# A change to a kernel

A Trainium2 kernel in Tile for eight cores. Each change is traced through the code before it is run; then its result is given, and at the end why.

## The reference

~~~python
import jax, jax.numpy as jnp
from jax import lax
import numpy as np
D_MODEL = 1024
BATCH = 1
SEQ = 2048
DEPTH = 1
POOL_WINDOWS = (2, 4, 8, 16)
POOL_GROUPS = len(POOL_WINDOWS)
POOL_GROUP_DIM = D_MODEL // 8
POOL_WIDTH = POOL_GROUPS * POOL_GROUP_DIM
HGRN_HEAD_DIM = 128
HGRN_HEADS = D_MODEL // HGRN_HEAD_DIM
HGRN_WIDTH = HGRN_HEADS * HGRN_HEAD_DIM
CHUNK = 64
NORM_EPS = 1e-6
IN_SIZES = (POOL_WIDTH, POOL_WIDTH, HGRN_WIDTH, HGRN_WIDTH, HGRN_WIDTH, HGRN_WIDTH, D_MODEL, D_MODEL)
IN_WIDTH = sum(IN_SIZES)
kernel_name = "hybrid_pool_hgrn2_gated_block"
def rms_norm(x, g):
    xf = x.astype(jnp.float32)
    y = xf * lax.rsqrt(jnp.mean(xf * xf, axis=-1, keepdims=True) + NORM_EPS)
    return (y * g.astype(jnp.float32)).astype(x.dtype)
def multiscale_pool(u):
    b, s, _ = u.shape
    uf = u.astype(jnp.float32)
    csum = lax.cumsum(uf, axis=1)
    pos = jnp.arange(s, dtype=jnp.float32) + 1.0
    outs = []
    for gi, w in enumerate(POOL_WINDOWS):
        sl = slice(gi * POOL_GROUP_DIM, (gi + 1) * POOL_GROUP_DIM)
        cg = csum[:, :, sl]
        prev = jnp.pad(cg, ((0, 0), (w, 0), (0, 0)))[:, :s]
        count = jnp.minimum(pos, float(w))[None, :, None]
        outs.append((cg - prev) / count - uf[:, :, sl])
    return jnp.stack(outs, axis=2)
def _hgrn2_chunk_step(state, inp):
    q, k, v, logf = inp
    cum = jnp.cumsum(logf, axis=2)
    o_inter = jnp.einsum('bhtk,bhkv->bhtv', q * jnp.exp(cum), state)
    c = q.shape[2]
    causal = jnp.tril(jnp.ones((c, c), dtype=bool))[:, :, None]
    diff = cum[:, :, :, None, :] - cum[:, :, None, :, :]
    decay = jnp.where(causal, jnp.exp(jnp.minimum(diff, 0.0)), 0.0)
    scores = jnp.sum(q[:, :, :, None, :] * k[:, :, None, :, :] * decay, axis=-1)
    o = o_inter + jnp.einsum('bhts,bhsv->bhtv', scores, v)
    last = cum[:, :, -1:, :]
    new_state = (jnp.exp(last[:, :, 0, :])[..., None] * state
                 + jnp.einsum('bhsk,bhsv->bhkv', k * jnp.exp(last - cum), v))
    return new_state, o
def hgrn2(q, k, v, logf):
    b, s, h, dk = q.shape
    n = s // CHUNK
    def to_chunks(t):
        return t.reshape(b, n, CHUNK, h, t.shape[-1]).transpose(1, 0, 3, 2, 4)
    state0 = jnp.zeros((b, h, dk, v.shape[-1]), jnp.float32)
    _, o = lax.scan(_hgrn2_chunk_step, state0,
                    (to_chunks(q), to_chunks(k), to_chunks(v), to_chunks(logf)))
    return o.transpose(1, 0, 3, 2, 4).reshape(b, s, h, v.shape[-1])
def setup_float32(seed: int = 0) -> dict:
    key = jax.random.key(0)
    ks = jax.random.split(key, 16)
    L, D = DEPTH, D_MODEL
    nrm = jax.random.normal
    return {
        "x": nrm(ks[0], (BATCH, SEQ, D), jnp.float32),
        "c": nrm(ks[1], (BATCH, D), jnp.float32),
        "w_ada": nrm(ks[2], (L, D, 3 * D), jnp.float32) * (0.5 * D ** -0.5),
        "b_ada": nrm(ks[3], (L, 3 * D), jnp.float32) * 0.02,
        "g_pre": 1.0 + 0.02 * nrm(ks[4], (L, D), jnp.float32),
        "g_post": 1.0 + 0.02 * nrm(ks[5], (L, D), jnp.float32),
        "w_in": nrm(ks[6], (L, D, IN_WIDTH), jnp.float32) * D ** -0.5,
        "pool_w": nrm(ks[7], (L, POOL_GROUPS, POOL_GROUP_DIM, POOL_GROUP_DIM), jnp.float32) * POOL_GROUP_DIM ** -0.5,
        "pool_scale": 1.0 + 0.02 * nrm(ks[8], (L, POOL_WIDTH), jnp.float32),
        "lb_logits": nrm(ks[9], (L, HGRN_WIDTH), jnp.float32),
        "hgrn_norm_g": 1.0 + 0.02 * nrm(ks[10], (L, HGRN_HEAD_DIM), jnp.float32),
        "w_pool_o": nrm(ks[11], (L, POOL_WIDTH, D), jnp.float32) * POOL_WIDTH ** -0.5,
        "w_hgrn_o": nrm(ks[12], (L, HGRN_WIDTH, D), jnp.float32) * HGRN_WIDTH ** -0.5,
        "w_out": nrm(ks[13], (L, D, D), jnp.float32) * D ** -0.5,
    }
def reference_float32(x, c, w_ada, b_ada, g_pre, g_post, w_in, pool_w, pool_scale, lb_logits,
              hgrn_norm_g, w_pool_o, w_hgrn_o, w_out):
    b, s, d = x.shape
    p = jax.nn.softmax(lb_logits.astype(jnp.float32), axis=0)
    lower_bounds = jnp.cumsum(p, axis=0) - p[0:1]
    split_idx = np.cumsum(IN_SIZES)[:-1].tolist()
    c_act = jax.nn.silu(c)
    for l in range(DEPTH):
        ada = c_act @ w_ada[l] + b_ada[l]
        shift, scale, gate = jnp.split(ada[:, None, :], 3, axis=-1)
        h = rms_norm(x, g_pre[l]) * (1.0 + scale) + shift
        (pv, pg, hq, hf, hi, hg, mg_pool, mg_hgrn) = jnp.split(h @ w_in[l], split_idx, axis=-1)
        pooled = multiscale_pool(pv)
        pooled = jnp.einsum('bsgc,gcd->bsgd', pooled, pool_w[l].astype(jnp.float32))
        pooled = pooled.reshape(b, s, POOL_WIDTH) * pool_scale[l]
        branch_a = (pooled.astype(x.dtype) * jax.nn.silu(pg)) @ w_pool_o[l]
        shp = (b, s, HGRN_HEADS, HGRN_HEAD_DIM)
        lb = jnp.clip(lower_bounds[l], 0.0, 1.0).reshape(HGRN_HEADS, HGRN_HEAD_DIM)
        zf = hf.astype(jnp.float32).reshape(shp)
        f = lb + (1.0 - lb) * jax.nn.sigmoid(zf)
        logf = jnp.log(jnp.maximum(f, 1e-30))
        k = 1.0 - f
        q = jax.nn.silu(hq.astype(jnp.float32)).reshape(shp)
        v = hi.astype(jnp.float32).reshape(shp)
        o = hgrn2(q, k, v, logf)
        o = rms_norm(o, hgrn_norm_g[l]).astype(x.dtype).reshape(b, s, HGRN_WIDTH)
        branch_b = (o * jax.nn.silu(hg)) @ w_hgrn_o[l]
        merged = jax.nn.sigmoid(mg_pool) * branch_a + jax.nn.sigmoid(mg_hgrn) * branch_b
        y = merged @ w_out[l]
        x = x + gate * rms_norm(y, g_post[l])
    return x
_drawn_inputs = setup_float32
def setup_float32(seed=0):
    import zlib
    import numpy as np
    out = dict(_drawn_inputs(seed))
    spreads = {}
    factors = {'g_pre': 6.838, 'g_post': 22.411, 'pool_scale': 26.62, 'hgrn_norm_g': 64.0}
    for name, (base, spread) in spreads.items():
        noise = np.random.default_rng([zlib.crc32(name.encode()), seed]).standard_normal(out[name].shape)
        drawn = base * np.exp(spread * noise) if base else spread * noise
        out[name] = __import__('jax').numpy.asarray(drawn.astype(out[name].dtype))
    for name, factor in factors.items():
        out[name] = (out[name] * factor).astype(out[name].dtype)
    return out
def setup_inputs():
    return {k: jnp.asarray(v).astype(jnp.bfloat16) for k, v in setup_float32(0).items()}
def reference(**inputs):
    out = reference_float32(**{k: v.astype(jnp.float32) for k, v in inputs.items()})
    return jax.tree.map(lambda v: v.astype(jnp.bfloat16), out)
~~~

## The kernel

This version passes the check below. Parts that the changes do not touch are left out, as marked.

~~~python
import ml_dtypes
import numpy as np
import concourse.bass as bass
from concourse import mybir
from concourse.libnrt import PhysicalAddress, get_dma_mask_from_physical, logical_to_physical_core_id
BF = mybir.dt.bfloat16
F32 = mybir.dt.float32
U8 = mybir.dt.uint8
ACT = mybir.ActivationFunctionType
OP = mybir.AluOpType
NCORE = 8
D = 1024
KT = 8
P = 128
HALF = 1024
HALO = 16
EPS = 1e-6
WINDOWS = (2, 4, 8, 16)
MASKED = (1, 2, 4, 8)
def input_shard_spec():
    m = ("core_a", "core_b", "hbm")
    return {"w_ada": (None, m, None), "c": (None, m)}
def _level_masks():
    out = np.zeros((P, len(MASKED), 8, 64), np.uint8)
    s = np.arange(P)[:, None]
    r = np.arange(64)[None, :]
    for i, b in enumerate(MASKED):
        t = (r // b) * 2 * b + b + r % b
        m = (s // (2 * b) == t // (2 * b)) & (s % (2 * b) < b)
        out[:, i, :, :] = m[:, None, :]
    return out.reshape(P, -1)
def _same_token(m, dtype):
    i = np.arange(P)
    return (i[:, None] % m == i[None, :] % m).astype(dtype)
def _core_table():
    tab = np.zeros((NCORE, 4 * HALO + 2), np.float32)
    for r in range(NCORE):
        pos = r * P + np.arange(HALO) + 1.0
        for g, w in enumerate(WINDOWS):
            tab[r, g * HALO : (g + 1) * HALO] = 1.0 / np.minimum(pos, w)
        tab[r, 64] = 0.0 if r == 0 else 1.0
        tab[r, 65] = 1.0
    return tab
def kernel(tc, ins, outs):
    nc = tc.nc
    V, S, G, T = nc.vector, nc.scalar, nc.gpsimd, nc.tensor
# ... lines 47 to 54 left out
    with contextlib.ExitStack() as es:
        cst = es.enter_context(tc.sbuf_pool(name="cst", bufs=1))
        wp = es.enter_context(tc.sbuf_pool(name="wp", bufs=1))
        hp = es.enter_context(tc.sbuf_pool(name="hp", bufs=1))
        wk = es.enter_context(tc.sbuf_pool(name="wk", bufs=2))
# ... lines 60 to 62 left out
        po = es.enter_context(tc.psum_pool(name="po", bufs=1))
        hand = {mybir.EngineType.PE, mybir.EngineType.SP, mybir.EngineType.Activation}
        start = contextlib.ExitStack()
        start.enter_context(tc.manual_schedule(engines=hand | {mybir.EngineType.Pool, mybir.EngineType.DVE}))
        x = ins["x"]
        w_in = ins["w_in"]
        xo = cst.tile([P, 2, D], BF, name="xo")
        xh = cst.tile([2 * HALO, D], BF, name="xh")
        crow = cst.tile([1, P], BF, name="crow")
        rows = cst.tile([48, P], BF, name="rows")
        ident = cst.tile([P, P], BF, name="ident")
        masks = cst.tile([P, 4, 512], U8, name="masks")
        tab = cst.tile([P, 66], F32, name="tab")
        mhalf = cst.tile([P, 8], F32, name="mhalf")
        epsb = cst.tile([P, 1], F32, name="epsb")
        pair = cst.tile([P, P], BF, name="pair")
        quad = cst.tile([P, P], F32, name="quad")
        gp4 = cst.tile([P, 256], BF, name="gp4")
        gp2 = cst.tile([P, 512], BF, name="gp2")
        wada = wp.tile([P, 3 * D], BF, name="wada", tag="w8", bufs=6)
        wh = wp.tile([P, KT, 4, P], BF, name="wh")
        wmg = [wp.tile([P, KT, 512], BF, name=f"wmg{i}", tag="w8", bufs=6) for i in range(4)]
        wpv = wp.tile([P, KT, 512], BF, name="wpv", tag="w8", bufs=6)
        wpg = wp.tile([P, KT, 512], BF, name="wpg", tag="w8", bufs=6)
        poolw = wp.tile([P, 4, P], BF, name="poolw")
        wpo = wp.tile([P, 4, D], BF, name="wpo", tag="w8", bufs=6)
        hall = [hp.tile([P, NCORE, KT, P], BF, name=f"hall{h}", tag="h16", bufs=2) for h in range(2)]
        dma = nc.sync.dma_start
        gdma = nc.gpsimd.dma_start
        def after(inst, on):
            tc.add_manual_dep(
                inst.ins,
                on.ins.name,
                mybir.DependencyInfo(mybir.DependencyClass.Sync, mybir.DependencyReason.DATA),
                reason="load order",
            )
            return inst
        def wcols(lo, n):
            return w_in[0, :, lo : lo + n].rearrange("(k p) n -> p k n", p=P)
        def load_wh(j, lo=0, hi=KT):
            src = w_in[0, lo * P : hi * P, bass.ds(pid * P + 1024 * (j + 1), P)]
            return dma(out=wh[:, lo:hi, j, :], in_=src.rearrange("(k p) n -> p k n", p=P))
        nc.scalar.dma_start(out=ident[:], in_=ident_d[:, :])
        dma(out=crow[:], in_=ins["c"][:, :])
        for i in range(2):
            dma(out=wada[:, i * D : (i + 1) * D], in_=ins["w_ada"][0, :, i * D : (i + 1) * D])
        dma(out=xo[:, 0, :], in_=x[0, bass.ds(pid * P, P), :])
        dma(out=xo[:, 1, :], in_=x[0, bass.ds(pid * P + HALF, P), :])
        dma(out=xh[0:HALO, :], in_=x[0, bass.ds((pid * P + 2 * HALF - HALO) % (2 * HALF), HALO), :])
        dma(out=xh[HALO:, :], in_=x[0, bass.ds(pid * P + HALF - HALO, HALO), :])
        load_wh(1, 0, 4)
        G.memset(mhalf[:], -0.5)
# ... lines 115 to 118 left out
        gdma(out=rows[20:21, :], in_=ins["hgrn_norm_g"][:, :])
        gdma(out=rows[21:45, :], in_=ins["b_ada"].rearrange("a (k p) -> (a k) p", p=P))
        ada_own = [cst.tile([P, n], F32, name=f"ada_own{n}") for n in (16, 8)]
        adac = [cst.tile([P, NCORE, n], F32, name=f"adac{n}") for n in (16, 8)]
        hts2 = hp.tile([P, 2, KT, P], BF, name="hts2")
        hts = [hts2[:, h] for h in range(2)]
        hpl = hp.tile([P, KT, 2 * P + 2 * HALO], BF, name="hpl")
        hth = hpl[:, :, 2 * P :]
        og = [hp.tile([P, NCORE, P], BF, name=f"og{h}") for h in range(2)]
        ogr = [hp.tile([P, NCORE, P], BF, name=f"ogr{h}") for h in range(2)]
        ces = contextlib.ExitStack()
        coll = ces.enter_context(
            tc.collective(
                replica_groups=[list(range(NCORE))],
                shared_outs=[adac[0][:], adac[1][:], hall[0][:], hall[1][:], ogr[0][:], ogr[1][:]],
                sems=8,
            )
        )
        sem = coll.sems
        srcs = [xo[:, 0, :], xo[:, 1, :], xh[:]]
        ss = cst.tile([P, 4], F32, name="ss")
        rs = cst.tile([P, 3], F32, name="rs")
        xp = {}
        def square(i):
            n = P if i < 2 else 2 * HALO
            sq = wk.tile([P, D], BF, name="sq", tag="tmp", bufs=4)
            if i == 0:
                S.activation(sq[:, 0:512], srcs[0][:, 0:512], ACT.Square, scale=1.0 / 32, accum_out=ss[:, 0:1])
                V.tensor_tensor_reduce(
                    sq[:, 512:], srcs[0][:, 512:], srcs[0][:, 512:], 1.0 / D, 0.0, OP.mult, OP.add, accum_out=ss[:, 3:4]
                )
                return
            S.activation(sq[0:n, :], srcs[i], ACT.Square, scale=1.0 / 32, accum_out=ss[0:n, i : i + 1])
        def rstd(i):
            if i == 0:
                V.scalar_tensor_tensor(rs[:, 0:1], ss[:, 0:1], EPS, ss[:, 3:4], OP.add, OP.add)
            else:
                V.tensor_scalar_add(rs[:, i : i + 1], ss[:, i : i + 1], EPS)
            G.tensor_tensor(rs[:, i : i + 1], rs[:, i : i + 1], mhalf[:, 0:1], OP.pow)
        dg = {}
        def diag(i):
            n = P if i < 2 else 2 * HALO
            dg[i] = cst.tile([P, 2, n], BF, name=f"dg{i}")
            V.tensor_scalar(dg[i][0:n, 0, :], ident[0:n, 0:n], rs[0:n, i : i + 1], None, OP.mult)
            V.scalar_tensor_tensor(dg[i][0:n, 1, :], ident[0:n, 0:n], rs[0:n, i : i + 1], dg[i][0:n, 0, :], OP.mult, OP.subtract)
        def normed(i):
            n = P if i < 2 else 2 * HALO
            groups = ((0, 1), (2, 3), (4, 6), (5, 7)) if i == 0 else ((0, 1, 4, 6), (2, 3, 5, 7))
            pools = (ptr, ptr, pmm, pmm) if i == 0 else (psc, psc) if i == 1 else (ptr, ptr)
            tags = {id(ptr): "tr", id(pmm): "mm", id(psc): "sc"}
            for p0 in range(0, len(groups), 2):
                ts = [pools[p0 + q].tile([P, 4, n], F32, name="xp", tag=tags[id(pools[p0 + q])]) for q in range(2)]
                for q in range(2):
                    for m, k in enumerate(groups[p0 + q]):
                        xp[i, k] = ts[q][:, m, :]
                        for e in range(2):
                            T.matmul(xp[i, k], srcs[i][0:n, k * P : (k + 1) * P], dg[i][0:n, e, :], start=e == 0, stop=e == 1)
        def modulate(i, ks):
            dst = hts[i] if i < 2 else hth
            for k in ks:
                src = xp[i, k]
                if k in (2, 3, 5, 7):
                    S.activation(dst[:, k, :], src, ACT.Identity, bias=sh[:, k : k + 1], scale=am[:, k : k + 1])
                else:
                    V.tensor_scalar(dst[:, k, :], src, am[:, k : k + 1], sh[:, k : k + 1], OP.mult, OP.add)
        def spread(h, part, sg_):
            inc = coll.remote_dma_broadcast_einops(hall[h][:, :, part, :], hts[h][:, part, :], remote_sem=sg_, repeat="R p k f -> S p R k f")
            coll.wait_inc(sg_, inc, acquire=[hall[h][:, :, part, :]])
        wz = gp2
        V.memset(wz[:], 0.0)
        wt = po.tile([P, 512], F32, name="wt", tag="o")
        def spin(n, m=512):
            for _ in range(n):
                T.matmul(wt[:, 0:m], wz[:, 0:P], wz[:, 0:m], start=True, stop=True)
        V.memset(ss[:], 1.0)
        spin(5)
        ccp = ptr.tile([P, 2], BF, name="ccp", tag="tr")
        T.transpose(ccp[:, 0:1], crow[:], ident[0:1, 0:1])
        spin(3)
        spin(1, P)
        ccol = cst.tile([P, 1], F32, name="ccol")
        V.tensor_copy(ccol[:], ccp[:, 0:1])
        csig = cst.tile([P, 1], F32, name="csig")
        S.activation(csig[:], ccol[:], ACT.Sigmoid)
        cact = cst.tile([P, 1], BF, name="cact")
        V.tensor_mul(cact[:], ccol[:], csig[:])
        adap = psc.tile([P, 24], F32, name="adap", tag="sc")
        def ada_part(i, adap):
            lo, n = ((0, 16), (16, 8))[i]
            for j in range(lo, lo + n):
                T.matmul(adap[:, j : j + 1], wada[:, j * P : (j + 1) * P], cact[:], start=True, stop=True)
            return V.tensor_copy(ada_own[i][:], adap[:, lo : lo + n])
        def ada_share(i):
            inc = coll.remote_dma_broadcast_einops(adac[i][:], ada_own[i][:], remote_sem=sem[(0, 7)[i]], repeat="R p j -> S p R j")
            coll.wait_inc(sem[(0, 7)[i]], inc, acquire=[adac[i][:]])
        ada_done = ada_part(0, adap)
        ada_share(0)
        square(0)
        square(1)
        for i in range(2):
            after(dma(out=wmg[0][:, :, i * 256 : (i + 1) * 256], in_=wcols(5120 + 256 * i, 256)), ada_done)
        load_wh(1, 4, 8)
        colp = pmm.tile([P, 48], BF, name="colp", tag="mm")
        T.transpose(colp[:, 0:45], rows[0:45, :], ident[0:45, 0:45])
        cols = cst.tile([P, 48], F32, name="cols")
        gb1 = cst.tile([P, 8], F32, name="gb1")
        rstd(0)
        V.tensor_copy(cols[:, 0:45], colp[:, 0:45])
        V.scalar_tensor_tensor(gb1[:], cols[:, 29:37], 1.0, cols[:, 0:8], OP.add, OP.mult)
        spin(4)
        diag(0)
        normed(0)
        adaf = cst.tile([P, 24], F32, name="adaf")
        V.tensor_reduce(adaf[:, 0:16], adac[0][:].rearrange("p r j -> p j r"), op=OP.add, axis=mybir.AxisListType.X)
        am = cst.tile([P, 8], F32, name="am")
        sh = cst.tile([P, 8], F32, name="sh")
        V.tensor_mul(am[:], adaf[:, 8:16], cols[:, 0:8])
        V.tensor_add(am[:], am[:], gb1[:])
        V.tensor_add(sh[:], adaf[:, 0:8], cols[:, 21:29])
        rstd(1)
        modulate(0, range(0, 4))
        spread(0, slice(0, 4), sem[1])
        modulate(0, range(4, 6))
        spread(0, slice(4, 6), sem[5])
        modulate(0, range(6, 8))
        spread(0, slice(6, 8), sem[6])
        mark = cst.tile([P, 1], BF, name="mark")
        begun = V.tensor_copy(mark[:], hts[0][:, 7, 0:1])
        after(load_wh(0), begun)
        load_wh(2)
        load_wh(3)
        dma(out=wada[:, 2 * D :], in_=ins["w_ada"][0, :, 2 * D :])
        diag(1)
        gates = hp.tile([P, 16, 2, P], BF, name="gates")
        halves = {}
        def gate_half(h, ms):
            if ms[0] == 0:
                halves[h] = pmm.tile([P, 4, P], F32, name="mg", tag="mm")
            for i in ms:
                for k in range(KT):
                    T.matmul(halves[h][:, i, :], wmg[0][:, k, i * P : (i + 1) * P], hts[h][:, k, :], start=k == 0, stop=k == KT - 1)
            if ms[-1] == 3:
                S.activation(gates[:, 0:4, h, :], halves[h][:], ACT.Sigmoid)
        def gate_group(i, j):
            mg = pmm.tile([P, 2, 2, P], F32, name="mg", tag="mm")
            for m in range(2):
                for k in range(KT):
                    T.matmul(mg[:, m], wmg[i][:, k, (2 * j + m) * P : (2 * j + m + 1) * P], hts2[:, :, k, :], start=k == 0, stop=k == KT - 1)
            lo = 4 * i + 2 * j
            S.activation(gates[:, lo : lo + 2], mg[:], ACT.Sigmoid)
# ... lines 269 to 272 left out
        gate_half(0, range(2, 4))
        gate_half(1, range(4))
        rstd(2)
        diag(2)
        normed(2)
        modulate(2, range(8))
        dma(out=masks[:], in_=mask_d[:, :].rearrange("p (l n) -> p l n", l=4))
        dma(out=tab[:], in_=tab_d[bass.ds(pid, 1), :].partition_broadcast(P))
        hold = cst.tile([P, 1], BF, name="hold")
        for h in range(2):
            V.tensor_copy(hpl[:, :, h * P : (h + 1) * P], hts[h])
        held = G.tensor_copy(hold[:], hth[:, 0, 0:1])
        spread(1, slice(0, KT), sem[2])
        after(dma(out=wpv[:], in_=wcols(0, 512)), held)
        dma(out=wmg[1][:], in_=wcols(5632, 512))
# ... lines 288 to 295 left out
        gpb = cst.tile([P, D], BF, name="gpb")
        def gate_vector(gpr):
            for n in range(2):
                gpp = pmm.tile([P, 512], F32, name="gpp", tag="mm")
                for k in range(4):
                    T.matmul(gpp[:, k * P : (k + 1) * P], gpr[:, 4 * n + k, :], ident[:], start=True, stop=True)
                S.copy(gpb[:, n * 512 : (n + 1) * 512], gpp[:])
                S.copy(gp2[64 * n : 64 * n + 64, :], gpp[64 * n : 64 * n + 64, :])
        class Head:
            pass
        CL = 2
        def chunks(tl, n):
            return tl[:, n * 512 : (n + 1) * 512].rearrange("p (g t c) -> p g c t", t=P, c=CL)
        def by_group(ps):
            return ps[:].rearrange("p (g c) t -> p g c t", c=CL)
        def chunk(tl, cc):
            return tl[:].rearrange("p (g t c) -> p g t c", t=P, c=CL)[:, cc // CL, :, cc % CL]
        def head_tiles(h):
            s = Head()
            s.h = h
            s.zf = {}
            s.q0 = wk.tile([P, HALF], BF, name="q0")
            s.qs = wk.tile([P, HALF], BF, name="qs")
            s.ks = wk.tile([P, HALF], BF, name="ks")
            s.ff = wk.tile([P, HALF], F32, name="ff")
            s.fb = wk.tile([P, HALF], BF, name="fb")
            s.vt = wk.tile([P, 8, P], BF, name="vt")
            s.sg = wk.tile([P, 8, P], BF, name="sg")
            return s
        def zf_part(s, n, ks):
            if ks[0] == 0:
                s.zf[n] = pmm.tile([P, 4, P], F32, name="zf", tag="mm")
            for k in ks:
                T.matmul(s.zf[n][:], wh[:, k, 1, :], hall[s.h][:, 4 * n : 4 * n + 4, k, :], start=k == 0, stop=k == KT - 1)
        def zf_group(s, n, ks=range(KT)):
            zf_part(s, n, ks)
# ... lines 332 to 337 left out
            if n == 1:
# ... lines 339 to 341 left out
                while b <= P:
                    tv = s.tf[-1][:].rearrange("p (n two c) -> p n two c", two=2, c=CL)
                    tn = wk.tile([P, HALF // b], F32, name=f"t{b}", bufs=1)
                    G.tensor_tensor(tn[:].rearrange("p (n c) -> p n c", c=CL), tv[:, :, 0, :], tv[:, :, 1, :], OP.mult)
                    s.tf.append(tn)
                    b *= 2
        def zq_group(s, n):
            zq = pmm.tile([P, 4, P], F32, name="zq", tag="mm")
            for k in range(KT):
                T.matmul(zq[:], wh[:, k, 0, :], hall[s.h][:, 4 * n : 4 * n + 4, k, :], start=k == 0, stop=k == KT - 1)
            sgq = wk.tile([P, 4, P], F32, name="sgq", tag="tmp", bufs=4)
            S.activation(sgq[:], zq[:], ACT.Sigmoid)
            V.tensor_mul(chunks(s.q0, n), by_group(zq), by_group(sgq))
            if n == 1:
                V.tensor_mul(s.qs[:], s.q0[:], s.fb[:])
        def zv_group(s, c2):
            zv = pmm.tile([P, 2, 256], F32, name="zv", tag="mm")
            for j in range(2):
                for k in range(KT):
                    T.matmul(zv[:, j, :], hall[s.h][:, 2 * c2 + j, k, :], wh[:, k, 2:4, :], start=k == 0, stop=k == KT - 1)
            S.copy(s.vt[:, 2 * c2 : 2 * c2 + 2, :], zv[:, :, 0:P])
            sgg = wk.tile([P, 2, P], F32, name="sgg")
            S.activation(sgg[:], zv[:, :, P:], ACT.Sigmoid)
            zg = wk.tile([P, 2, P], F32, name="zg")
            S.copy(zg[:], zv[:, :, P:])
            G.tensor_mul(s.sg[:, 2 * c2 : 2 * c2 + 2, :], zg[:], sgg[:])
        carry = [None]
        def attention(s):
            h = s.h
            sc = wk.tile([P, 8, P], BF, name="sc")
            scf = sc[:].rearrange("p c t -> p (c t)")
            for n in range(2):
                p0 = psc.tile([P, 4, P], F32, name="p0", tag="sc")
                for c in range(4):
                    T.matmul(p0[:, c, :], chunk(s.ks, 4 * n + c), chunk(s.q0, 4 * n + c), start=True, stop=True)
                V.tensor_mul(sc[:, 4 * n : 4 * n + 4, :], p0[:], ident[:].unsqueeze(1).to_broadcast([P, 4, P]))
            yield
            b = 1
            li = 0
            while b <= 64:
                m = P // (2 * b)
                mm = m * 8 // CL
                pl = psc.tile([P, 8, 64], F32, name="pl", tag="sc")
                for c in range(8):
                    qv = chunk(s.qs, c).rearrange("p (n two b) -> p n two b", two=2, b=b)[:, :, 1, :]
                    T.matmul(pl[:, c, :], chunk(s.ks, c), qv, start=True, stop=True)
                if b < 64:
                    tb = wk.tile([P, HALF // (2 * b)], BF, name=f"tb{2 * b}", bufs=1)
# ... lines 390 to 396 left out
                if b <= 8:
                    dst = scf.rearrange("p (n two b) -> p n two b", two=2, b=b)[:, :, 1, :]
                    plv = pl[:].rearrange("p c (n b) -> p (c n) b", b=b)
                    V.copy_predicated(dst, masks[:, li, :].rearrange("p (n b) -> p n b", b=b), plv)
                else:
                    for i in range(m):
                        lo = 2 * b * i
                        S.copy(sc[lo : lo + b, :, lo + b : lo + 2 * b], pl[lo : lo + b, :, b * i : b * i + b])
                b *= 2
                li += 1
                yield
            kp = ptr.tile([P, 8, P], BF, name="kp", tag="tr")
            for c in range(8):
                T.transpose(kp[:, c, :], chunk(s.ks, c), ident[:])
            kt = wk.tile([P, 8, P], BF, name="kt", bufs=1)
            S.copy(kt[:], kp[:])
            yield
            sb = wk.tile([P, 8, P], BF, name="sb", bufs=1)
            last = s.tf[-1]
            for n in range(2):
                ds = ptr.tile([P, 4, P], F32, name="ds", tag="tr")
                for c in range(4):
                    T.matmul(ds[:, c, :], kt[:, 4 * n + c, :], s.vt[:, 4 * n + c, :], start=True, stop=True)
                for c in range(4):
# ... lines 421 to 423 left out
                    sf = wk.tile([P, P], F32, name="sf", bufs=4)
# ... lines 425 to 430 left out
            so = cst.tile([P, 8], F32, name=f"so{h}")
            yield
            for n in range(2):
                op = (po if n == 0 else ptr).tile([P, 4, P], F32, name="op", tag="o" if n == 0 else "tr")
# ... lines 435 to 440 left out
                osq = wk.tile([P, 4, P], BF, name="osq", tag="tmp", bufs=4)
# ... lines 442 to 445 left out
                G.tensor_scalar_add(so[:, sn], so[:, sn], EPS)
                G.tensor_tensor(so[:, sn], so[:, sn], mhalf[:, 0:4], OP.pow)
                yield
                yield
                on = wk.tile([P, 4, P], F32, name="on", tag="tmp", bufs=4)
# ... lines 451 to 453 left out
            if h == 0:
                ada_share(1)
            inc = coll.remote_dma_broadcast_einops(ogr[h][:], og[h][:], remote_sem=sem[3 + h], rearrange="R p S v -> S p R v")
            coll.wait_inc(sem[3 + h], inc, acquire=[ogr[h][:]])
        pa = hp.tile([P, 4, 2 * P], BF, name="pa")
        seg = HALO + P
        pst = {}
        def pool_v(g):
            w = WINDOWS[g]
            pv = pmm.tile([P, 512], F32, name="pv", tag="mm")
            gs = slice(g * P, (g + 1) * P)
            for k in range(KT):
                T.matmul(pv[:, 0 : 2 * P + 2 * HALO], wpv[:, k, gs], hpl[:, k, :], start=k == 0, stop=k == KT - 1)
            u = wk.tile([P, 2, seg], F32, name="u")
            V.tensor_copy(u[:, :, HALO:], pv[:, 0:256].rearrange("p (h t) -> p h t", h=2))
            V.tensor_mul(
                u[:, :, 0:HALO],
                pv[:, 256 : 256 + 2 * HALO].rearrange("p (h t) -> p h t", h=2),
                tab[:, 64:66].unsqueeze(2).to_broadcast([P, 2, HALO]),
            )
            cur = u
            st = 1
            while st < w:
                nx = wk.tile([P, 2, seg], F32, name=f"ws{st}", tag="ws")
                lo = 2 * st - 1
                V.tensor_tensor(nx[:, :, lo:], cur[:, :, lo:], cur[:, :, lo - st : seg - st], OP.add)
                cur = nx
                st *= 2
            pl_ = wk.tile([P, 1, HALO], F32, name="pl_")
            V.tensor_tensor(pl_[:, 0, 0:HALO], cur[:, 0, HALO : 2 * HALO], tab[:, g * HALO : (g + 1) * HALO], OP.mult)
            pb = wk.tile([P, 2, P], BF, name="pb")
            V.scalar_tensor_tensor(pb[:], cur[:, :, HALO:], 1.0 / w, u[:, :, HALO:], OP.mult, OP.subtract)
            V.tensor_sub(pb[:, 0, 0:HALO], pl_[:, 0, 0:HALO], u[:, 0, HALO : 2 * HALO])
            pst[g] = pb
        def pool_g(g):
            gs = slice(g * P, (g + 1) * P)
            pg = pmm.tile([P, 2, P], F32, name="pg", tag="mm")
            for k in range(KT):
                T.matmul(pg[:], wpg[:, k, gs], hts2[:, :, k, :], start=k == 0, stop=k == KT - 1)
            sp = wk.tile([P, 2, P], F32, name="sp")
            S.activation(sp[:], pg[:], ACT.Sigmoid)
            V.tensor_mul(sp[:], sp[:], pg[:])
            pst[g] = (pst[g], sp)
        def pool_p(g):
            pb, sp = pst[g]
            pp = ptr.tile([P, 2, P], F32, name="pp", tag="tr")
            T.matmul(pp[:], poolw[:, g, :], pb[:], start=True, stop=True)
            V.scalar_tensor_tensor(pa[:, g, :], pp[:].rearrange("p h t -> p (h t)"), cols[:, 16 + g : 17 + g], sp[:].rearrange("p h t -> p (h t)"), OP.mult, OP.mult)
        ma = hp.tile([P, 8, 2, P], BF, name="ma")
        def branch_a(j):
            ba = pmm.tile([P, 4, P], F32, name="ba", tag="mm")
            for m in range(4):
                for g in range(4):
                    T.matmul(ba[:, m, :], wpo[:, g, (4 * j + m) * P : (4 * j + m + 1) * P], pa[:, g, 0:P], start=g == 0, stop=g == 3)
            V.tensor_mul(ma[:, 4 * j : 4 * j + 4, 0, :], ba[:], gates[:, 4 * j : 4 * j + 4, 0, :])
        bas = {}
        def branch_a2(i):
            for n in range(2):
                bas[i, n] = (pmm if i else ptr).tile([P, 4, 64], F32, name="ba2", tag="mm" if i else "tr")
                for m in range(4):
                    for g in range(4):
                        T.matmul(
                            bas[i, n][:, m, :],
                            wpo[:, g, (4 * n + m) * P : (4 * n + m + 1) * P],
                            pa[:, g, P + 64 * i : P + 64 * i + 64],
                            start=g == 0,
                            stop=g == 3,
                        )
        def gated(i, n):
            ts = slice(64 * i, 64 * i + 64)
            cs = slice(4 * n, 4 * n + 4)
            V.tensor_mul(ma[:, cs, 1, ts], bas[i, n][:], gates[:, cs, 1, ts])
        mbs, ots, yps = {}, {}, {}
        def o_in(h):
            gp_ = ptr.tile([P, 8, P], BF, name="gp_", tag="tr")
            for k in range(KT):
                T.transpose(gp_[:, k, :], ogr[h][:, k, :], ident[:])
            ots[h] = wk.tile([P, 8, P], BF, name="ot", tag="omt", bufs=2)
            S.activation(ots[h][:], gp_[:], ACT.Copy, scale=cols[:, 20:21])
            mbs[h] = wk.tile([P, 8, P], BF, name="mb", tag="q0")
        gens = []
        def tick():
            for g in list(reversed(gens)):
                try:
                    next(g)
                except StopIteration:
                    gens.remove(g)
# ... lines 541 to 566 left out
        ada_part(1, psc.tile([P, 24], F32, name="adap", tag="sc"))
        who = hp.tile([P, KT, D], BF, name="who", tag="h16", bufs=2)
        wout = hp.tile([P, KT, D], BF, name="wout", tag="h16", bufs=2)
        dma(out=who[:], in_=ins["w_hgrn_o"][0].rearrange("(k p) n -> p k n", p=P))
        dma(out=wout[:], in_=ins["w_out"][0].rearrange("(k p) n -> p k n", p=P))
        dma(out=pair[:], in_=pair_d[:, :])
        dma(out=quad[:], in_=quad_d[:, :])
        def gate_project():
            gp = cst.tile([P, 8], BF, name="gp")
            V.tensor_reduce(adaf[:, 16:24], adac[1][:].rearrange("p r j -> p j r"), op=OP.add, axis=mybir.AxisListType.X)
            V.tensor_add(adaf[:, 16:24], adaf[:, 16:24], cols[:, 37:45])
            V.tensor_mul(gp[:], adaf[:, 16:24], cols[:, 8:16])
            gpr = wk.tile([P, 8, P], BF, name="gpr", tag="tmp", bufs=4)
            V.tensor_copy(gpr[:], gp[:].unsqueeze(2).to_broadcast([P, 8, P]))
            gate_vector(gpr)
        for step in "V0 m10 G0 V1 m11 P0 G1 V2 m20 P1 G2 V3 m21 P2 G3 m30 O0 P3 m31".split():
            a = int(step[1])
            if step == "m30":
                gate_project()
            if step[0] == "V":
                pool_v(a)
            elif step[0] == "G":
                pool_g(a)
            elif step[0] == "P":
                pool_p(a)
                continue
            elif step[0] == "O":
                o_in(a)
                continue
            else:
                gate_group(a, int(step[2]))
            tick()
        while gens:
            tick()
        late.close()
        es.enter_context(tc.manual_schedule(engines=hand | {mybir.EngineType.DVE}))
        colq = [512 * (e % 2) + 256 * (e // 2) for e in range(4)]
        S.activation(hold[:], gates[:, 15, 1, 0:1], ACT.Sqrt)
# ... lines 605 to 609 left out
        outb = [
            wk.tile([P, D], BF, name="outb0", tag="qs"),
            wk.tile([P, 512], BF, name="outb1", tag="ks"),
            wk.tile([P, 256], BF, name="outb2", tag="fb"),
            wk.tile([P, 256], BF, name="outb3", tag="vt"),
        ]
        recv = [[wp.tile([P, 4, D], BF, name=f"recv{h}{j}", tag="w8", bufs=6) for j in range(2)] for h in range(2)]
        x2 = wk.tile([P, 512], BF, name="x2", tag="sg")
        x4 = wk.tile([P, 2, 256], BF, name="x4", tag="kt", bufs=1)
# ... lines 619 to 626 left out
        recvq = wp.tile([P, 2, 4, 512], BF, name="recvq", tag="w8", bufs=6)
# ... lines 628 to 631 left out
        for j in range(2):
            dma(out=recvq[:, j], in_=x[0, 0:512, 0:512].rearrange("(r p) d -> p r d", p=P))
        gat = es.enter_context(tc.collective(replica_groups=[list(range(NCORE))], shared_outs=landings, sems=12))
        def landing(g, j):
            if g < 2:
                return recv[g][j][0 : (P, 64)[g]]
            return recvq[64 * (g - 2) : 64 * (g - 1), j]
        def source(g, n):
            return outb[0][:, pieces[0][n]] if g == 0 else outb[g][64 * n : 64 * n + 64, :]
        def sem_of(g, n, j):
            return gat.sems[4 * g + 2 * n + j if g < 2 else 4 + 2 * g + j]
        expect = {}
        pieces = [(slice(0, 512), slice(512, 1024))] * 2 + [(slice(0, 256), slice(256, 512))] * 2
        def send(*groups):
            for arm in tc.SwitchCoreId([mybir.EngineType.Pool], n=128):
                rank = arm.logical % NCORE
                base = arm.logical - rank
                phys = [logical_to_physical_core_id(base + r, arm.node_id_4) for r in range(NCORE)]
                dst = PhysicalAddress.from_phys(phys[0], node_id=arm.node_id_4)
                incs = [bin(get_dma_mask_from_physical(p, phys[0])).count("1") for p in phys]
                j = rank // 4
                for g in groups:
                    if rank > 0 or g > 1:
                        for n, sl in enumerate(pieces[g]):
                            gat.remote_dma(
                                landing(g, j)[:, rank % 4, sl],
                                source(g, n),
                                remote_sem=sem_of(g, n, j),
                                pid=dst.pnc,
                                routing_id=dst.rid,
                                dma_engine_mask=get_dma_mask_from_physical(phys[rank], phys[0]),
                            )
                    if rank == 0:
                        if g == 0:
                            gat.wait_entry_barrier(synchronizes=landings)
                        if g < 2:
                            expect[g] = (sum(incs[1:4]), sum(incs[4:8]))
                        else:
                            expect[g] = (2 * sum(incs[0:4]), 2 * sum(incs[4:8]))
        def collect(g):
            whole = [slice(0, 512)]
            for n, sl in enumerate(pieces[g] if g < 2 else whole):
                for j in range(2):
                    for arm in tc.SwitchCoreId([mybir.EngineType.Pool], n=128):
                        if arm.logical % NCORE == 0:
                            gat.wait_inc(sem_of(g, n, j), expect[g][j], acquire=[landing(g, j)[:, :, sl]])
            rows_ = out[0, HALF * (g > 0) : HALF * (g > 0) + HALF, :].rearrange("(r p) d -> p r d", p=P)
            if g < 2:
                rows_ = rows_[0 : (P, 64)[g]]
                with tc.If(pid == 0):
                    for n, sl in enumerate(pieces[g]):
                        if g == 0 or n == 0:
                            for i in range(n, n + 1 + g):
                                dma(out=rows_[:, 0, pieces[g][i]], in_=source(g, i))
                        for j in range(2):
                            lo = 1 - j
                            dma(out=rows_[:, 4 * j + lo : 4 * j + 4, sl], in_=landing(g, j)[:, lo:, sl])
                return
        def store4():
            rows_ = out[0, HALF:, :].rearrange("(r p) d -> p r d", p=P)
            with tc.If(pid == 0):
                for g in (2, 3):
                    for j in range(2):
                        for e in range(2):
                            dma(
                                out=rows_[32 * g : 32 * g + 32, 4 * j : 4 * j + 4, 512 * e : 512 * e + 512],
                                in_=landing(g, j)[32 * e : 32 * e + 32],
                            )
        def branch_b(h, n):
            bb = pmm.tile([P, 4, P], F32, name="bb", tag="mm")
            for i in range(4):
                for k in range(KT):
                    T.matmul(bb[:, i, :], who[:, k, (4 * n + i) * P : (4 * n + i + 1) * P], ots[h][:, k, :], start=k == 0, stop=k == KT - 1)
            tm = wk.tile([P, 4, P], BF, name="tm", tag="tmp", bufs=4)
            V.tensor_mul(tm[:], bb[:], gates[:, 8 + 4 * n : 12 + 4 * n, h, :])
            V.tensor_add(mbs[h][:, 4 * n : 4 * n + 4, :], tm[:], ma[:, 4 * n : 4 * n + 4, h, :])
        banks = ((0, 512), (512, 256), (768, 256))
        def project(h, n, ks):
            lo, w = banks[n]
            if ks[0] == 0:
                yps[h, n] = (psc if n < 2 else pmm).tile([P, w], F32, name="yp", tag="sc" if n < 2 else "mm")
            for k in ks:
                T.matmul(yps[h, n][:], mbs[h][:, k, :], wout[:, k, lo : lo + w], start=k == 0, stop=k == KT - 1)
        subs = ((0, 320), (320, 192))
        def project2(n, ks):
            lo, w = subs[n]
            first = (1, n) not in yps
            if first:
                yps[1, n] = psc.tile([P, w], F32, name="yq", tag="sc")
# ... lines 721 to 729 left out
        def project4(g, ks):
            first = g not in yps
            if first:
                yps[g] = pmm.tile([P, 256], F32, name="yf", tag="mm")
# ... lines 734 to 743 left out
        def merge(g, ms):
            bbs[g, ms[0]] = pmm.tile([P, 4, 64], F32, name="bh", tag="mm")
            for m in ms:
                for k in range(KT):
                    T.matmul(
                        bbs[g, ms[0]][:, m - ms[0], :],
                        who[:, k, m * P : m * P + P],
                        ots[1][:, k, 64 * g : 64 * g + 64],
                        start=k == 0,
                        stop=k == KT - 1,
                    )
        def join(g, ms):
            lo, n = ms[0], len(ms)
            ts = slice(64 * g, 64 * g + 64)
            tm = wk.tile([P, 4, 64], BF, name="tm", tag="tmp", bufs=4)
            V.tensor_mul(tm[:, 0:n], bbs[g, lo][:, 0:n], gates[:, 8 + lo : 8 + lo + n, 1, ts])
            V.tensor_add(mbs[1][:, lo : lo + n, ts], tm[:, 0:n], ma[:, lo : lo + n, 1, ts])
        def inverse(ysum):
            yr = wk.tile([P, 1], F32, name="yri", bufs=4)
            S.activation(yr[:], ysum[:], ACT.Sqrt, bias=epsb[:])
            V.reciprocal(yr[:], yr[:])
            return yr
        def square2(yss, yt, n):
            lo, w = subs[n]
            ysq = wk.tile([P, 512], BF, name="ysq", tag="tmp", bufs=4)
            S.activation(ysq[:, 0:w], yps[1, n][:], ACT.Square, scale=1.0 / 32, accum_out=yss[:, n : n + 1])
            V.tensor_mul(yt[:, lo : lo + w], yps[1, n][:], gp2[:, lo : lo + w])
        yss4, yts4 = {}, {}
        def square4(g):
            yss4[g] = wk.tile([P, 1], F32, name="yss4")
            yts4[g] = wk.tile([P, 256], F32, name="yt4", tag="ff")
            ysq = wk.tile([P, 512], BF, name="ysq", tag="tmp", bufs=4)
            S.activation(ysq[:, 0:256], yps[g][:], ACT.Square, scale=1.0 / 32, accum_out=yss4[g][:])
            V.tensor_mul(yts4[g][:], yps[g][:], gp4[:])
        lo4, hi4 = range(0, 4), range(4, 8)
        def finish():
            ys = wk.tile([P, 3], F32, name="ys")
            yr = wk.tile([P, 1], F32, name="yr")
            yt = wk.tile([P, D], F32, name="yt", tag="ff")
            for n, (lo, w) in enumerate(banks):
                yp = yps[0, n]
                ysq = wk.tile([P, 512], BF, name="ysq", tag="tmp", bufs=4)
# ... lines 786 to 813 left out
        yss2 = wk.tile([P, 2], F32, name="yss2")
        yhl = wk.tile([P, 4], BF, name="yhl")
        yt2 = wk.tile([P, 512], F32, name="yt2", tag="ff")
# ... lines 817 to 823 left out
        ysum = ptr.tile([P, 1], F32, name="ysum", tag="tr")
# ... lines 825 to 836 left out
        def total4(g):
            sums[g] = ptr.tile([P, 1], F32, name="ysum", tag="tr")
            T.matmul(sums[g][:], quad[:], yss4[g][:], start=True, stop=True)
        def out4(g):
            yr4 = inverse(sums[g])
            V.scalar_tensor_tensor(outb[g][:], yts4[g][:], yr4[:], x4[:, g - 2, :], OP.mult, OP.add)
# ... lines 843 to 855 left out
~~~

## The check

Each version is built for the chip and then run in the instruction-level simulator with its race detector on. The run must end, and the outputs must be finite and agree with the reference within bounds. A version can fail by a data race, a semaphore race, a deadlock, NaN or inf, wrong values, a read of memory that it has not written, or a refusal by the build. The simulator fills memory that was never written with NaN and refuses most reads of bytes that still belong to an earlier tile. Tile gives a tile its slot at its first write; tiles of one tag take their slots in the order in which the code first writes them, while other ready work may be reordered; a deadlock over slots is found when the kernel is built. The race detector takes semaphore waits and drains, with what follows from them, as order. Queue order serves between TensorE's matmuls and transposes, except in the row-tile case below; on another engine it does not order a compute instruction's write after an earlier compute instruction's read, whatever the distance. It also counts as data races, when nothing orders them, two engines on one PSUM bank and 32-partition quadrant, reads included; two matmuls from different row tiles of one tiling mode into one bank and quadrant; and two Pool instructions in which different Q7 cores both read or both write the same 16 partitions, the cores being counted from each operand's start partition. A wait on an engine's compute instruction covers its earlier compute instructions. Most reads of SBUF or PSUM bytes last written under another tensor's name are refused, padding included.

## Change 1, to the kernel above

~~~diff
--- before.py
+++ after.py
@@ -119,7 +119,8 @@
         gdma(out=rows[20:21, :], in_=ins["hgrn_norm_g"][:, :])
         gdma(out=rows[21:45, :], in_=ins["b_ada"].rearrange("a (k p) -> (a k) p", p=P))
         ada_own = [cst.tile([P, n], F32, name=f"ada_own{n}") for n in (16, 8)]
-        adac = [cst.tile([P, NCORE, n], F32, name=f"adac{n}") for n in (16, 8)]
+        adab = cst.tile([P, NCORE + 1, 16], F32, name="adab")
+        adac = [adab[:, 0:NCORE, :], cst.tile([P, NCORE, 8], F32, name="adac8")[:]]
         hts2 = hp.tile([P, 2, KT, P], BF, name="hts2")
         hts = [hts2[:, h] for h in range(2)]
         hpl = hp.tile([P, KT, 2 * P + 2 * HALO], BF, name="hpl")
@@ -130,7 +131,7 @@
         coll = ces.enter_context(
             tc.collective(
                 replica_groups=[list(range(NCORE))],
-                shared_outs=[adac[0][:], adac[1][:], hall[0][:], hall[1][:], ogr[0][:], ogr[1][:]],
+                shared_outs=[adac[0], adac[1], hall[0][:], hall[1][:], ogr[0][:], ogr[1][:]],
                 sems=8,
             )
         )
@@ -139,6 +140,7 @@
         ss = cst.tile([P, 4], F32, name="ss")
         rs = cst.tile([P, 3], F32, name="rs")
         xp = {}
+        ON_ACT = (2, 3, 5, 7)
         def square(i):
             n = P if i < 2 else 2 * HALO
             sq = wk.tile([P, D], BF, name="sq", tag="tmp", bufs=4)
@@ -155,29 +157,23 @@
             else:
                 V.tensor_scalar_add(rs[:, i : i + 1], ss[:, i : i + 1], EPS)
             G.tensor_tensor(rs[:, i : i + 1], rs[:, i : i + 1], mhalf[:, 0:1], OP.pow)
-        dg = {}
-        def diag(i):
-            n = P if i < 2 else 2 * HALO
-            dg[i] = cst.tile([P, 2, n], BF, name=f"dg{i}")
-            V.tensor_scalar(dg[i][0:n, 0, :], ident[0:n, 0:n], rs[0:n, i : i + 1], None, OP.mult)
-            V.scalar_tensor_tensor(dg[i][0:n, 1, :], ident[0:n, 0:n], rs[0:n, i : i + 1], dg[i][0:n, 0, :], OP.mult, OP.subtract)
         def normed(i):
             n = P if i < 2 else 2 * HALO
-            groups = ((0, 1), (2, 3), (4, 6), (5, 7)) if i == 0 else ((0, 1, 4, 6), (2, 3, 5, 7))
+            xn = wk.tile([P, D], BF, name="xn", tag="tmp", bufs=4)
             pools = (ptr, ptr, pmm, pmm) if i == 0 else (psc, psc) if i == 1 else (ptr, ptr)
             tags = {id(ptr): "tr", id(pmm): "mm", id(psc): "sc"}
-            for p0 in range(0, len(groups), 2):
-                ts = [pools[p0 + q].tile([P, 4, n], F32, name="xp", tag=tags[id(pools[p0 + q])]) for q in range(2)]
-                for q in range(2):
-                    for m, k in enumerate(groups[p0 + q]):
-                        xp[i, k] = ts[q][:, m, :]
-                        for e in range(2):
-                            T.matmul(xp[i, k], srcs[i][0:n, k * P : (k + 1) * P], dg[i][0:n, e, :], start=e == 0, stop=e == 1)
+            ts = [pl.tile([P, 4, n], BF, name="xp", tag=tags[id(pl)]) for pl in pools]
+            for a in range(2):
+                V.tensor_scalar(xn[0:n, a * 512 : a * 512 + 512], srcs[i][0:n, a * 512 : a * 512 + 512], rs[0:n, i : i + 1], None, OP.mult)
+                for k in ((0, 1, 2, 3), (4, 6, 5, 7))[a]:
+                    on_act = k in ON_ACT
+                    xp[i, k] = ts[on_act + (2 * a if i == 0 else 0)][:, 2 * a + (k % 2 if a == 0 else (k - 4) // 2), :]
+                    T.transpose(xp[i, k], xn[0:n, k * P : (k + 1) * P], ident[0:n, 0:n])
         def modulate(i, ks):
             dst = hts[i] if i < 2 else hth
             for k in ks:
                 src = xp[i, k]
-                if k in (2, 3, 5, 7):
+                if k in ON_ACT:
                     S.activation(dst[:, k, :], src, ACT.Identity, bias=sh[:, k : k + 1], scale=am[:, k : k + 1])
                 else:
                     V.tensor_scalar(dst[:, k, :], src, am[:, k : k + 1], sh[:, k : k + 1], OP.mult, OP.add)
@@ -185,17 +181,14 @@
             inc = coll.remote_dma_broadcast_einops(hall[h][:, :, part, :], hts[h][:, part, :], remote_sem=sg_, repeat="R p k f -> S p R k f")
             coll.wait_inc(sg_, inc, acquire=[hall[h][:, :, part, :]])
         wz = gp2
-        V.memset(wz[:], 0.0)
+        G.memset(wz[:], 0.0)
         wt = po.tile([P, 512], F32, name="wt", tag="o")
         def spin(n, m=512):
             for _ in range(n):
                 T.matmul(wt[:, 0:m], wz[:, 0:P], wz[:, 0:m], start=True, stop=True)
         V.memset(ss[:], 1.0)
-        spin(5)
         ccp = ptr.tile([P, 2], BF, name="ccp", tag="tr")
         T.transpose(ccp[:, 0:1], crow[:], ident[0:1, 0:1])
-        spin(3)
-        spin(1, P)
         ccol = cst.tile([P, 1], F32, name="ccol")
         V.tensor_copy(ccol[:], ccp[:, 0:1])
         csig = cst.tile([P, 1], F32, name="csig")
@@ -209,9 +202,10 @@
                 T.matmul(adap[:, j : j + 1], wada[:, j * P : (j + 1) * P], cact[:], start=True, stop=True)
             return V.tensor_copy(ada_own[i][:], adap[:, lo : lo + n])
         def ada_share(i):
-            inc = coll.remote_dma_broadcast_einops(adac[i][:], ada_own[i][:], remote_sem=sem[(0, 7)[i]], repeat="R p j -> S p R j")
-            coll.wait_inc(sem[(0, 7)[i]], inc, acquire=[adac[i][:]])
+            inc = coll.remote_dma_broadcast_einops(adac[i], ada_own[i][:], remote_sem=sem[(0, 7)[i]], repeat="R p j -> S p R j")
+            coll.wait_inc(sem[(0, 7)[i]], inc, acquire=[adac[i]])
         ada_done = ada_part(0, adap)
+        spin(2)
         ada_share(0)
         square(0)
         square(1)
@@ -221,20 +215,17 @@
         colp = pmm.tile([P, 48], BF, name="colp", tag="mm")
         T.transpose(colp[:, 0:45], rows[0:45, :], ident[0:45, 0:45])
         cols = cst.tile([P, 48], F32, name="cols")
-        gb1 = cst.tile([P, 8], F32, name="gb1")
         rstd(0)
         V.tensor_copy(cols[:, 0:45], colp[:, 0:45])
-        V.scalar_tensor_tensor(gb1[:], cols[:, 29:37], 1.0, cols[:, 0:8], OP.add, OP.mult)
+        V.tensor_copy(adab[:, 8, 0:8], colp[:, 21:29])
+        V.tensor_scalar_add(adab[:, 8, 8:16], colp[:, 29:37], 1.0)
         spin(4)
-        diag(0)
         normed(0)
         adaf = cst.tile([P, 24], F32, name="adaf")
-        V.tensor_reduce(adaf[:, 0:16], adac[0][:].rearrange("p r j -> p j r"), op=OP.add, axis=mybir.AxisListType.X)
+        V.tensor_reduce(adaf[:, 0:16], adab[:].rearrange("p r j -> p j r"), op=OP.add, axis=mybir.AxisListType.X)
+        sh = adaf
         am = cst.tile([P, 8], F32, name="am")
-        sh = cst.tile([P, 8], F32, name="sh")
         V.tensor_mul(am[:], adaf[:, 8:16], cols[:, 0:8])
-        V.tensor_add(am[:], am[:], gb1[:])
-        V.tensor_add(sh[:], adaf[:, 0:8], cols[:, 21:29])
         rstd(1)
         modulate(0, range(0, 4))
         spread(0, slice(0, 4), sem[1])
@@ -248,7 +239,6 @@
         load_wh(2)
         load_wh(3)
         dma(out=wada[:, 2 * D :], in_=ins["w_ada"][0, :, 2 * D :])
-        diag(1)
         gates = hp.tile([P, 16, 2, P], BF, name="gates")
         halves = {}
         def gate_half(h, ms):
@@ -273,7 +263,6 @@
         gate_half(0, range(2, 4))
         gate_half(1, range(4))
         rstd(2)
-        diag(2)
         normed(2)
         modulate(2, range(8))
         dma(out=masks[:], in_=mask_d[:, :].rearrange("p (l n) -> p l n", l=4))
@@ -571,18 +560,20 @@
         dma(out=wout[:], in_=ins["w_out"][0].rearrange("(k p) n -> p k n", p=P))
         dma(out=pair[:], in_=pair_d[:, :])
         dma(out=quad[:], in_=quad_d[:, :])
-        def gate_project():
+        def gate_rows():
             gp = cst.tile([P, 8], BF, name="gp")
-            V.tensor_reduce(adaf[:, 16:24], adac[1][:].rearrange("p r j -> p j r"), op=OP.add, axis=mybir.AxisListType.X)
+            V.tensor_reduce(adaf[:, 16:24], adac[1].rearrange("p r j -> p j r"), op=OP.add, axis=mybir.AxisListType.X)
             V.tensor_add(adaf[:, 16:24], adaf[:, 16:24], cols[:, 37:45])
             V.tensor_mul(gp[:], adaf[:, 16:24], cols[:, 8:16])
             gpr = wk.tile([P, 8, P], BF, name="gpr", tag="tmp", bufs=4)
             V.tensor_copy(gpr[:], gp[:].unsqueeze(2).to_broadcast([P, 8, P]))
-            gate_vector(gpr)
+            return gpr
         for step in "V0 m10 G0 V1 m11 P0 G1 V2 m20 P1 G2 V3 m21 P2 G3 m30 O0 P3 m31".split():
             a = int(step[1])
-            if step == "m30":
-                gate_project()
+            if step == "G3":
+                gpr = gate_rows()
+            if step == "P3":
+                gate_vector(gpr)
             if step[0] == "V":
                 pool_v(a)
             elif step[0] == "G":
~~~

### Trace

1. Hunks in order:
- `adab` [P,9,16] F32 replaces the first `adac`; `adac` becomes two access patterns, the first over rows 0 to 7 of `adab`, the second over tile `adac8`.
- `shared_outs` and `ada_share` drop their `[:]`.
- `ON_ACT` names the tuple. `diag` and `dg` go.
- `normed` scales x into `xn` (tag "tmp", 4 slots), then transposes into bf16 PSUM tiles on tags "tr", "mm" and "sc".
- The `wz` memset moves to Pool; nine early spins go, and `spin(2)` comes after `ada_part(0)`.
- Row 8 of `adab` takes the bias; the reduce sums nine rows; `sh` is `adaf`.
- `gate_project` splits: `gate_rows` at "G3", `gate_vector` at "P3".

2. Do the transposes name each PSUM position once? For i=0, a=0:
- k=0 gives tile 0 position 0, and k=1 tile 0 position 1.
- k=2 gives tile 1 position 0, and k=3 tile 1 position 1.

For i=0, a=1, the tile is `on_act + 2` and the position is `2 + (k - 4) // 2`:
- k=4 gives tile 2 position 2, and k=6 tile 2 position 3.
- k=5 gives tile 3 position 2, and k=7 tile 3 position 3.

For i=1 and 2, tile 0 takes k=0,1,4,6 and tile 1 takes 2,3,5,7, at positions 0 to 3. There is no duplicate, and `modulate` reads only `xp[i, k]` views that were written. The unwritten halves of the i=0 tiles have no reader.

3. Is each transpose legal and complete? `T.transpose(xp[i, k], xn[0:n, k * P : (k + 1) * P], ident[0:n, 0:n])` has a bf16 input, a bf16 identity and a bf16 output of [128,n]. The Trainium skill says a 2-byte transpose writes pairs as 4-byte words, and that even, unit-step, word-aligned runs land where they are addressed. Here n is 128 or 32, and position starts are multiples of 64 bytes or more. A tile is at most 4*128*2 = 1024 bytes, inside one bank. Such a transpose clears bits over its bank, but nothing accumulates in these banks meanwhile. All inputs start at partition 0, so different row tiles do not arise.

4. Can T write a bank while V or S reads it? V-side chunks (0,1,4,6) and S-side chunks (2,3,5,7) never share a tile. T's later writes to a tile and `modulate`'s reads of it are ordered by Tile's same-bank tracking, and every transpose is emitted before any `modulate` of that i. Closed.

5. PSUM slots at `normed(0)`: "tr" has `ccp`, then two `xp`; "mm" has `colp`, then two `xp`. `ccp` ends at the `ccol` copy. `colp`'s readers are now `cols[:, 0:45]` and the two `adab` writes, all ahead of the `xn` instructions on V. First writes keep the old order. Pool counts are left out, but these are the same numbers of tiles per tag as before, and no reader of an earlier tile sits behind a waiter.

6. Slots of "tmp": `sq` for i=0, `sq` for i=1, `xn` for i=0, and later ones. Each `xn` is 2048 bytes, as is `sq`. Its readers are eight transposes that wait only for `xn` and for earlier PSUM readers. The removed `diag` took the wait from G's `pow` to V; now `V.tensor_scalar(xn...)` reads `rs[0:n, i : i + 1]` and carries that wait itself. For i=2, rows 0:32 of `xh` are loaded by two 16-row DMAs. Every element of `xn[0:n]` is written before it is read.

7. Who writes `adab` before the nine-row reduce? Rows 0 to 7 come by remote write, acquired by `coll.wait_inc(..., acquire=[adac[i]])`. Row 8 is written by `V.tensor_copy(adab[:, 8, 0:8], colp[:, 21:29])` and by `V.tensor_scalar_add(adab[:, 8, 8:16], colp[:, 29:37], 1.0)`. The partition's bytes 0 to 511 belong to the peers and 512 to 575 to V, so an early arrival cannot meet the local write. All carry the name `adab`. The `colp` reads start at byte 42 or 58: multiples of 2, which the skill allows for bf16 PSUM reads. Tile orders the V reads after the V writes.

8. Values: column j<8 becomes the shift sum plus b_ada; column 8+j becomes the scale sum plus b_ada plus 1. Then `am` = (sum + 1 + b) * g_pre, equal to the old `adaf*g + gb1`. `sh[:, k : k + 1]` reads `adaf` columns 0 to 7; `gate_rows` later writes only columns 16 to 23. The real numerical change is that x*rstd is rounded to bf16 once before the affine, where a two-term diagonal held more. This is one independent rounding per element near 2^-9, beside the bf16 rounding that `hts` already has. It carries no per-token bias.

9. `G.memset(wz[:], 0.0)` writes SBUF, legal on Pool. Its first reader is now `spin(2)` on T, later `spin(4)`; Tile supplies the cross-engine wait. The later `S.copy(gp2[...])` is ordered after the T reads by the same tracking. `wt` has no reader, and the spins carry no needed wait.

10. Does `gate_rows` at "G3" precede `ada_share(1)`? That call is in `attention` for h=0, after its last yield. Ticks in the loop: V0, m10, G0, V1, m11, G1, V2, m20, G2, V3, m21 make 11 before "G3"; the old place had 12. The printed yields of one attention are 1 + 7 + 1 + 1 + 4 = 14, so the end is the 15th resume or a later one. By the printed yields head 0 therefore needs at least four ticks before the loop; the passing order needed at least three. Lines 541 to 566, where it starts, are left out. `ada_part(1)` stands just before the loop, so the send falls inside it; only an end exactly on tick 12 would break the new place. The printed lines do not show that.

11. `gpr` holds a "tmp" slot over two ticks, "G3" and "m30". One attention opens at most an `on` and the next `osq` in two such ticks, leaving a slot spare. `gate_vector` then takes two "mm" tiles in turn, each freed by `S.copy`. `gp2`, `gpb` and `gpr` all precede their later readers. A second attention in the same final phase would add two more, but the heads are staggered by the loop in which the first must end.

12. No printed line yields a fault. The riskiest new access is the nine-row reduce over a tile shared by peers and V, closed by the acquire on rows 0 to 7 and the disjoint row 8. What remains is the extra rounding and the one-tick margin in step 10. The forecast is a pass.

Verdict before the run: it passes the check (chance of passing: 83 in 100).

### Result

The version passed the check.

## Why change 1 passed

A near version gave wrong values:

~~~text
AssertionError: relative error 9.910409e-01 > 2e-2
assert 0.9910409121694435 < 0.02
~~~

From that version to this one:

~~~diff
--- before.py
+++ after.py
@@ -168,5 +168,5 @@
                 for k in ((0, 1, 2, 3), (4, 6, 5, 7))[a]:
                     on_act = k in ON_ACT
-                    xp[i, k] = ts[on_act + (2 * a if i == 0 else 0)][:, k // 2, :]
+                    xp[i, k] = ts[on_act + (2 * a if i == 0 else 0)][:, 2 * a + (k % 2 if a == 0 else (k - 4) // 2), :]
                     T.transpose(xp[i, k], xn[0:n, k * P : (k + 1) * P], ident[0:n, 0:n])
         def modulate(i, ks):
~~~

The easiest place to break is where each transposed chunk lands. The code lets V and S each have tiles of four positions, and `modulate` runs only after all of `normed(i)`, so two chunks sharing a position lose the earlier one.

The line that keeps it right is the index `2 * a + (k % 2 if a == 0 else (k - 4) // 2)`. It gives k=0,1 positions 0,1; k=2,3 positions 0,1; k=4,6 positions 2,3; and k=5,7 positions 2,3. `on_act` separates the V chunks from the S chunks, so no pair of tile and position repeats.

The near version had `k // 2`. There k=0 and 1 both take position 0 of the V tile, and k=2 and 3 both take position 1 of the S tile. Chunk 1 overwrites chunk 0, and chunk 3 overwrites chunk 2, for every i. `xp[i, 0]` and `xp[i, 2]` then name the wrong data: written, finite and ordered, so only the comparison sees it. That matches `relative error 9.910409e-01`. The message names no chunk, but only that line differs.

The rest holds because a 2-byte transpose never accumulates (the Trainium skill), and row 8 of `adab` is V's alone, with rows 0 to 7 acquired.

On a chip. No chip run of this version is shown, and a pass in the simulator leaves that open.

The trace in hindsight. The forecast was right. Step 2 decided it: it ran the position formula for every k and found no repeat, which is exactly what the near version lacked.

Step 12 called the nine-row reduce the riskiest access; the near run shows the chunk index was at least as easy to break.

Step 10 rested on left-out lines. Its count, 11 ticks before "G3" against 12 before "m30", is right, and the pass shows `gate_rows` did not read `adac8` before its data was acquired. Step 11's slot margin also leaned on unseen lines; the build and run finished, so no slot deadlock arose. Step 8's extra bf16 rounding stays within the bound.

To carry over. When transposed chunks are packed into shared PSUM tiles by a computed index, list tile and position for every chunk and check that none repeats before the first reader runs.
